# A change to a kernel

A Trainium2 kernel in raw Bass. Each change is traced through the code before it is run; then its result is given, and at the end why.

## The inputs

From the reference program:

~~~python
D_MODEL = 1024
BATCH = 1
SEQ = 1024
DEPTH = 1
DEC_BATCH = 8
DEC_SEQ = 1
PAST_LEN = 8192
PAGE_SIZE = 128
D_MIX = D_MODEL
D_HGRN = D_MIX // 2
D_S5 = D_MIX - D_HGRN
HGRN_HEAD_DIM = 128
HGRN_HEADS = D_HGRN // HGRN_HEAD_DIM
HGRN_CHUNK = 64
S5_GROUP_CH = 16
S5_GROUPS = D_S5 // S5_GROUP_CH
S5_STATE = 64
D_FF = ((8 * D_MODEL // 3 + 127) // 128) * 128
CONV_W = 3
D_IN_PROJ = 4 * D_HGRN + D_S5
ALPHA = (2 * DEPTH) ** 0.25
BETA = (8 * DEPTH) ** -0.25
LN_EPS = 1e-5
RMS_EPS = 1e-6
F_FLOOR = 1e-20
kernel_name = "hymba_hgrn2_s5_convffn_deepnorm_step"
~~~

The reference program's inputs, by name, type and shape:

~~~text
x_prompt: float32 [1, 1024, 1024]
x_sample: float32 [8, 1, 1024]
state_hgrn: float32 [1, 8, 4, 128, 128]
state_s5_re: float32 [1, 8, 32, 64]
state_s5_im: float32 [1, 8, 32, 64]
cache_ffn_conv: float32 [1, 8, 2, 5632]
w_in: float32 [1, 1024, 2560]
hgrn_lb_logits: float32 [1, 512]
hgrn_norm_g: float32 [1, 128]
s5_lambda_re: float32 [1, 32, 64]
s5_lambda_im: float32 [1, 32, 64]
s5_log_dt: float32 [1, 32]
s5_b_re: float32 [1, 32, 64, 16]
s5_b_im: float32 [1, 32, 64, 16]
s5_c_re: float32 [1, 32, 16, 64]
s5_c_im: float32 [1, 32, 16, 64]
s5_d: float32 [1, 512]
w_glu: float32 [1, 512, 512]
w_out: float32 [1, 1024, 1024]
ln1_g: float32 [1, 1024]
ln1_b: float32 [1, 1024]
w_ffn_up: float32 [1, 1024, 5632]
ffn_conv_w: float32 [1, 3, 5632]
ffn_conv_b: float32 [1, 5632]
w_ffn_down: float32 [1, 2816, 1024]
ln2_g: float32 [1, 1024]
ln2_b: float32 [1, 1024]
~~~

## The kernel

This version passes the check below. Parts that the changes do not touch are left out, as marked.

~~~python
import concourse.bass as bass
from concourse import mybir
from contextlib import ExitStack
F32 = mybir.dt.float32
F32R = mybir.dt.float32r
ALU = mybir.AluOpType
ACT = mybir.ActivationFunctionType
P = 128
D = 1024
KD = D // P
TP = 1024
NS = 8
T = TP + NS
NB = 3
CW = T // NB
HEADS = 4
CH = 128
NC = TP // CH
FF = 2816
JT = FF // P
G = 32
GC = G // HEADS
PR = GC // 2
SS = 64
L = 8
NL = TP // L
# ... lines 27 to 43 left out
LEVELS = [1, 2, 4, 8, 16, 32, 64]
# ... lines 45 to 47 left out
HB = CH // 2
# ... lines 49 to 64 left out
Z_AFTER = {1: "z", 2: "zh", 3: "zl"}
LO_BEGIN, LO_END = 11, OUT_N + 2
# ... lines 67 to 72 stand in the diff
    ("v 1 v", "1", "1", "1 v", "3", "1 v 2", "1", ""),
    ("v 1", "1", "1", "1 v", "3", "1 v 2", "1", ""),
    ("v 1", "1", "1", "2", "3", "8", "1", ""),
]
# ... lines 77 to 84 stand in the diff
    o, queue = [], []
    def unit(n, parts=None):
        last = len(rows_of(n)) - 1
# ... lines 88 to 245 left out
KH = KD // 2
# ... lines 247 to 302 left out
    before, user = {}, {}
    for st in STAGES:
# ... lines 305 to 312 left out
class Lane:
    def __init__(self, eng, own):
        self.eng, self.own, self.count, self.last = eng, own, {}, None
    def __call__(self, ins, event=None, by=1):
# ... lines 317 to 320 left out
        sem = self.own if event is None else event
        ins.then_inc(sem, by)
        key = id(sem)
        self.count[key] = self.count.get(key, 0) + by
        self.last = (sem, self.count[key])
# ... lines 326 to 330 left out
def layer(nc, xT, w_units, w_v, w_glu, w_out, w_up, w_dn, s5q, s5p, dskip, lbl, normg, lnp, convp, s0, cache_old,
          yT, hp, s5st, cache_new, hs, cache_row0):
    ctx = ExitStack()
    with ctx:
        def sb(name, shape, dt=F32, c=ctx):
            return c.enter_context(nc.sbuf_tensor(name, shape, dt))
        def sem(name):
            return ctx.enter_context(nc.semaphore(name))
# ... lines 339 to 346 left out
        ones_rms = sb("ones_rms", [P, P])
        ones_ln = sb("ones_ln", [P, P])
        eps_rms, eps_ln = sb("eps_rms", [P, 1]), sb("eps_ln", [P, 1])
        lb, oml, lbt = sb("lb", [P, HEADS]), sb("oml", [P, HEADS]), sb("lbt", [P, 3, HEADS])
        ng, ln_sb = sb("ng", [P, 1]), sb("ln_sb", [P, 4, KD])
        psum = ctx.enter_context(nc.psum_tensor("psum", [P, 8, 512], F32))
# ... lines 353 to 355 left out
        st = [sb(f"st{i}", [P, GC * (NS + NL)], F32, ph1) for i in range(3)]
# ... lines 357 to 359 left out
        TM = sb("TM", [P, GC, P], F32, pa)
        BT = [sb(f"BT{i}", [P, PR, P], F32, pa) for i in range(2)]
        prm = [sb(f"prm{i}", [P, 320], F32, pa) for i in range(2)]
        lam = sb("lam", [P, 3, G // 2], F32, pa)
# ... lines 364 to 370 left out
        KS = sb("KS", [P, 2, P], F32, pa)
# ... lines 372 to 374 left out
        Ysb = sb("Ysb", [P, GC, NS + NL], F32, pa)
# ... lines 376 to 378 left out
        bb = [sb(f"bb{i}", [P, PR, 16], F32, pa) for i in range(2)]
        s5o = sb("s5o", [P, 2, PR, NS + 1], F32, pa)
        ta5, tb5 = sb("ta5", [P, 1024], F32, pa), sb("tb5", [P, 1024], F32, pa)
        WB = [H5[i][:, :, NS + 1:NS + 1 + NL] for i in range(2)]
        pa.close()
# ... lines 384 to 396 stand in the diff
        S_all = sb("S_all", [P, NC + 1, P], F32, pb)
        S0 = sb("S0", [P, NS, P], F32, pb)
        O = sb("O", [P, T], F32, pb)
        VB = sb("VB", [P, NS, P], F32, pb)
        ybuf = sb("ybuf", [P, GC * (NS + NL)], F32, pb)
        sgm = sb("sgm", [P, T], F32, pb)
        zb = [x[:, 0:T] for x in (sgm, *st)]
        ys = [x[:, :].rearrange("p (t n) -> p n t", t=L) for x in (*st, ybuf)]
        pb.close()
# ... lines 406 to 409 left out
        R = sb("R", [P, KD, T])
# ... lines 411 to 419 left out
        RS = sb("RS", [P, T])
        sqacc = RS[:, 0:2 * CW].rearrange("p (i n) -> p i n", i=2)
# ... lines 422 to 427 left out
        hb = [sb(f"hb{i}", [P, T]) for i in range(2)]
        cp = [sb(f"cp{i}", [P, 20]) for i in range(2)]
# ... lines 430 to 435 stand in the diff
        def sems(names):
            return (sem(x) for x in names.split())
        def two(name):
            return [sem(f"{name}{i}") for i in range(2)]
        loaded = two("loaded")
        hi_done, lo_done = sems("hi_done lo_done")
        mm_done = sem("mm_done")
        evac = two("evac")
# ... lines 444 to 450 stand in the diff
        wv_hi, wv_lo, x_used = sems("wv_hi wv_lo x_used")
        st_out = [sem(f"st_out{i}") for i in range(3)]
        prm_in, (lam_in, u_in, t_in) = two("prm_in"), sems("lam_in u_in t_in")
        p_dt, p_e, p_ang, p_sin, wb_ready, ca_ready, k_ready = sems("p_dt p_e p_ang p_sin wb_ready ca_ready k_ready")
        h5_ready, ys_out, s5_full, s5_out = sems("h5_ready ys_out s5_full s5_out")
        fq_in, (sg_in, s0_in, hp_saved, hs_saved) = two("fq_in"), sems("sg_in s0_in hp_saved hs_saved")
        sig_done, sg_done, kf_ready, qp_ready, lv_ready = sems("sig_done sg_done kf_ready qp_ready lv_ready")
# ... lines 458 to 477 stand in the diff
        rs_out = [sem(f"rs_out{i}") for i in range(4)]
        down_evac = sem("down_evac")
        r_saved = two("r_saved")
        t_sum, t_hi, t_lo = sems("t_sum t_hi t_lo")
        block = ctx.enter_context(nc.Block())
        def banks(slot):
            return psum[:, 3 * slot:3 * slot + 3, 0:CW]
        v_all = V[:, :, :].rearrange("p c n -> p (c n)")
        xb = [x[:, 0:T] for x in st] + [v_all[:, T * i:T * i + T] for i in range(X_BUFS - 3)]
# ... lines 487 to 497 left out
        def decay(h, m):
            if m == 1:
                return FZ[h % 2][:, 0:TP]
            return DP[h % 2][:, TP - 2 * TP // m:TP - TP // m]
# ... lines 502 to 507 left out
        def blk(b):
            return slice(CW * b, CW * b + CW)
        def evacuated_last(m, b):
            return last_evac, LAST.index((m, b)) + 1
        def square(n):
            if n >= KD * (NB - 1) + SQ_SLOTS:
                return hb[1][:, blk(n % KD - SQ_SLOTS)]
            return ub[n % SQ_SLOTS // NB][:, blk(n % NB)]
# ... lines 516 to 547 left out
        def t_place(x):
            k0, b = {"T1": (0, 0), "T2": (KH, 1), "T4": (KH, 0), "T3": (0, 1)}[x[:2]]
# ... lines 550 to 575 left out
        def _(sp):
# ... lines 577 to 584 left out
            def store_unit(n):
                sp.wait_ge(*evacuated(n))
                dst = uscr[n] if n < F_N else fscr[n - F_N]
                sp.dma_start(dst, st[n % 3][:, 0:T]).then_inc(st_out[n % 3], 16)
            def load_u(c):
# ... lines 590 to 595 left out
                for s in range(L):
                    sp.dma_start(U[16 * s:16 * s + 16, :, NS:NS + NL], v[:, :, NL * (7 - s):NL * (8 - s)]).then_inc(u_in, 16)
                sp.dma_start(U[16 * 7:16 * 8, :, 0:NS], v[:, :, TP:T]).then_inc(u_in, 16)
# ... lines 599 to 614 stand in the diff
                sp.dma_start(prm[c][:, :], s5p[c]).then_inc(prm_in[c], 16)
            for k in range(X_BUFS, KD):
# ... lines 617 to 619 left out
            for k in range(KD):
                if k == X_BUFS:
# ... lines 622 to 628 stand in the diff
                    if c < DIRECT[0]:
                        store_unit(c)
# ... lines 631 to 635 left out
                    sp.dma_start(prm[(c + 1) % 2][:, :], s5p[c + 1]).then_inc(prm_in[(c + 1) % 2], 16)
                elif kind == "s5_k":
# ... lines 638 to 649 stand in the diff
                    sp.wait_ge(*freed(("s5_y", c, 3)))
                    sp.wait_ge(*freed(("s5_y", c, 2)))
                    sp.dma_start(yscr[c], Ysb[:, :, :].rearrange("p g n -> p (g n)")).then_inc(ys_out, 16)
                elif kind == "hp_load":
                    if c == 0:
                        sp.wait_ge(*filled(("values", NC - 1, "")))
                    elif c >= 2:
                        sp.wait_ge(*filled(("o", c - 2, "s")))
                    for i, dst in enumerate((FZ, Q)):
# ... lines 659 to 662 left out
                    if c:
# ... lines 664 to 667 left out
                        sp.dma_start(SG[(c - 1) % 2][:, :], fscr[n - F_N]).then_inc(sg_in, 16)
# ... lines 669 to 672 left out
                elif kind == "s0_load":
# ... lines 674 to 679 left out
                    sp.dma_start(S0[:, :, :], s0[:, c].rearrange("b d e -> d b e")).then_inc(s0_in, 16)
# ... lines 681 to 685 left out
                elif kind == "save":
                    sp.wait_ge(sn_ready, c + 1)
                    sp.dma_start(hs[:, c].rearrange("b d e -> d b e"), S0[:, :, :]).then_inc(hs_saved, 16)
                    sp.wait_ge(*freed(("kv", c, 1)))
                    sp.dma_start(hp[c], S_all[:, NC, :]).then_inc(hp_saved, 16)
                elif kind == "fin" and step[2] == NB - 1 and c < HEADS - 1:
                    sp.wait_ge(o_full, NB * (c + 1))
                    sp.dma_start(oscr[c], O[:, :]).then_inc(o_out, 16)
                elif kind == "y_load":
                    if c < 3:
# ... lines 696 to 706 stand in the diff
                    for m in range(2, KD):
                        sp.dma_start(WOR[m - 2][:, :], w_out[m]).then_inc(stage_in[m - 2], 16)
                elif kind == "res_load":
# ... lines 710 to 712 left out
                    for m in range(KD):
                        sp.dma_start(R[:, m, :], xT[m]).then_inc(row_in[m], 16)
# ... lines 715 to 739 left out
            def store_cache(j):
                for s in range(2):
                    sp.wait_ge(*full(j, s))
                    sp.dma_start(cache_new[2 * j + s], ub[s][:, TP:2 + T]).then_inc(cache_out[s], 16)
            def residual_in(q, m):
# ... lines 745 to 753 left out
                elif m == 3:
                    sp.wait_ge(a_ready, j + 1)
# ... lines 756 to 767 left out
            for b0, b1 in ((0, 2), (2, NB)):
                sp.wait_ge(x1_hi, KD * b1)
                for m in range(KD):
                    sp.dma_start(rscr[m][:, CW * b0:CW * b1], R[:, m, CW * b0:CW * b1]).then_inc(r_saved[b0 // 2], 16)
            for (kind, j), before, nxt in zip(STAGES[1:], STAGES, STAGES[2:] + [None]):
# ... lines 773 to 805 left out
                else:
# ... lines 807 to 811 left out
                    for m in range(KD):
                        if m >= 4:
                            weights_in(("last", j, m))
                        sp.dma_start(R[:, m, :], rscr[m]).then_inc(row_in[m], 16)
# ... lines 816 to 825 stand in the diff
            for s in range(2):
                sp.wait_ge(cache_out[s], 16 * JT)
        @block.scalar
        def _(act):
# ... lines 830 to 838 left out
            def out_hi(m):
                act.wait_ge(stage_in[m - 2], 16)
                act.wait_ge(*freed(("kv", HEADS - 1, 1)))
# ... lines 842 to 859 left out
            for step in ORDER:
# ... lines 861 to 939 left out
                elif kind == "level" and step[2] >= ACT_LEVEL:
                    l = step[2]
                    hh = LEVELS[l - 1]
                    ps, fr = use(step)
                    act.wait_ge(lv_ready, len(LEVELS) * c + l)
# ... lines 945 to 972 left out
                elif kind == "ms":
# ... lines 974 to 978 left out
                    me(act.activation(KTQ[:, blk(b)], ps[:, 0:CW], ACT.Ln, bias=eps_rms[:, :]), fr)
# ... lines 980 to 986 stand in the diff
                    me(act.activation(XH[:, c, TP:T], ys[c][:, 0:NS, 0], ACT.Copy), g_hi)
# ... lines 988 to 994 stand in the diff
                        act.wait_ge(o_full, NB * c + b + 1)
# ... lines 996 to 1000 left out
                elif kind == "s5_param":
                    act.wait_ge(lam_in, 16)
                    me(act.activation(sm[:, 0, :], lam[:, 2, :], ACT.Exp), p_dt)
# ... lines 1004 to 1033 left out
            def layer_norm1():
# ... lines 1035 to 1037 left out
                for b in range(NB):
# ... lines 1039 to 1050 left out
                    act.wait_ge(var1, b + 1)
# ... lines 1052 to 1061 left out
            def evacuate_tile(j, s):
                if j:
# ... lines 1064 to 1066 left out
                    act.wait_ge(a_lo, j)
# ... lines 1068 to 1073 left out
                act.activation(b3(hb[s][:, :]), banks(s), ACT.Identity, scale=cp[s][:, 2:3], bias=cp[s][:, 3:4]).then_inc(h_full[s], 1)
            def take(j, name, group, s, b, bank):
                act.wait_ge(group_done, group_count(j, group))
                act.wait_ge(conv_done, 2 * (j - 1) + s + 1)
                act.activation(ubq(s, b), psum[:, bank, 0:QW], ACT.Copy).then_inc(piece, 1)
            def tap(j, s):
                act.wait_ge(cp_in[s], 16 * (j + 1))
                if s == 0 and j - 1 == held_row:
                    act.wait_ge(a_ready, j)
                elif s == 0:
                    act.wait_ge(a_lo, j)
# ... lines 1085 to 1087 left out
                act.activation(hb[s][:, :], ub[s][:, 2:2 + T], ACT.Identity, scale=cp[s][:, 2:3], bias=cp[s][:, 3:4]).then_inc(h_full[s], 1)
            def silu(j):
                act.wait_ge(conv_done, 2 * j + 2)
                act.activation(hb[1][:, :], hb[1][:, :], ACT.Silu).then_inc(silu_done, 1)
            def gated_hi(j):
                q = part_of(j)
                act.wait_ge(a_ready, j + 1)
                if q:
                    act.wait_ge(down_done, KD * q)
                act.activation(gated("H", j - PARTS[q][0]), a_row(j), ACT.Copy).then_inc(a_hi, 1)
# ... lines 1098 to 1201 left out
            act.wait_ge(a_lo, JT)
            def squares(b):
                for m in range(KD):
                    act.wait_ge(xc2, KD * b + m + 1)
                    n = KD * b + m - SQ_SLOTS
                    if 0 <= n < KD * (NB - 1) and n % KD < 5:
                        act.wait_ge(sq_used, 4 * (n // KD) + max(n % KD, 1))
                    elif 0 <= n < KD * (NB - 1):
                        act.wait_ge(sq_high, 2 * (NB + n // KD) + max(n % KD - 5, 1))
                    me(act.activation(square(KD * b + m), R[:, m, blk(b)], ACT.Square), sq2)
            def inverse(b):
                act.wait_ge(var2, b + 1)
                me(act.activation(hb[0][:, blk(b)], psum[:, 7, 0:CW], ACT.Ln, bias=eps_ln[:, :]))
# ... lines 1215 to 1221 stand in the diff
            squares(0)
            inverse(0)
# ... lines 1224 to 1227 left out
            act.wait_ge(mean2, NB - 1)
# ... lines 1229 to 1232 left out
        def _(pool):
# ... lines 1234 to 1259 left out
            for step in ORDER:
# ... lines 1261 to 1265 left out
                elif kind == "hp_a" and step[1:] == (0, 0):
                    pool.wait_ge(ys_out, 16 * HEADS)
                    pool.wait_ge(s5_out, 16 * HEADS)
                    me(pool.memset(SC[0][:, :, :], 0.0))
                    me(pool.memset(SC[1][:, :, :], 0.0))
                    me(pool.memset(DG[:, :, :], 0.0))
                    me(pool.memset(S_all[:, 0, :], 0.0), consts)
            def add_squares_x1(b, m):
                pool.wait_ge(sq1, KD * b + m + 1)
                if m > 1:
                    pool.wait_ge(sq1_low, 4 * b + m - 1)
                a = sqacc[:, 0, :]
# ... lines 1278 to 1284 stand in the diff
                    elif b == 0:
# ... lines 1286 to 1295 stand in the diff
                kind, j, x = w
# ... lines 1297 to 1304 left out
            for w in JOBS:
                if w[0] != "combo":
                    if w == ("tile", 1, 1):
                        pool.wait_ge(x1_lo, KD * NB)
                    elif w == ("last", len(PARTS) - 1, 3):
                        pool.wait_ge(a_lo, JT)
                    lo(w)
            def add_squares(b, m):
                pool.wait_ge(sq2, KD * b + m + 1)
                a = sqacc[:, 0, :]
                if m == 1 and b:
                    pool.wait_ge(var2, b)
                pool.tensor_tensor(a, square(KD * b) if m == 1 else a, square(KD * b + m), ALU.add).then_inc(sq_used, 1)
# ... lines 1318 to 1332 stand in the diff
                w_h, w_l = wh[slot][:, k * P:(k + 1) * P], wl[slot][:, k * P:(k + 1) * P]
                for p_, (w, x) in enumerate(((w_h, xh), (w_h, xl), (w_l, xh))):
                    ins = nc.tensor.matmul(psum[:, 3 * slot + b, 0:CW], w, x[:, k, blk(b)],
# ... lines 1336 to 1346 left out
            class Use:
                def __init__(self, name):
# ... lines 1349 to 1351 left out
                    self.ps = psum[:, 6 + self.b, :]
                def done(self, ins):
                    ins.then_inc(fill[self.b], 1)
            def out_rows(i, rows):
                m, b = OUTS[i]
                for k in rows:
                    w_h, w_l = (w[m - 2][:, k * P:(k + 1) * P] for w in (WOH, WOL))
                    for p_, (w, x) in enumerate(((w_h, XH), (w_h, XL), (w_l, XH))):
                        last = nc.tensor.matmul(psum[:, out_bank(i), 0:CW], w, x[:, k, blk(b)],
                                                start=(k == AHEAD[0] and p_ == 0), stop=(k == HEADS - 1 and p_ == 2))
                return last
# ... lines 1363 to 1368 stand in the diff
                    i, s, rows = step[2], c % 2, rows_of(c)
# ... lines 1370 to 1397 left out
                elif kind == "values":
                    cols = slice(c * P, c * P + P)
                    u = Use((kind, c, ""))
                    if c == NC:
                        pe.wait_ge(xs_in, 16)
# ... lines 1403 to 1433 left out
                elif kind == "s5_d":
# ... lines 1435 to 1437 left out
                    for q in (step[2],):
                        for i, x in enumerate(("re", "im")):
# ... lines 1440 to 1445 left out
                                                            start=True, stop=True)
# ... lines 1447 to 1453 stand in the diff
                        o = [[x.ps[:, n * (NS + NL):(n + 1) * (NS + NL)] for x in u] for n in range(len(pairs))]
                        for n, pair in enumerate(pairs):
                            for e, g in enumerate(pair):
                                nc.tensor.matmul(o[n][e], TM[:, g, :], U[:, g, 0:NS + NL], start=(n == 0), stop=False, skip_group_check=True)
                        for n, pair in enumerate(pairs):
                            for i in range(2):
                                for e, g in enumerate(pair):
                                    r, lo = g // 2, SS * e
                                    last = nc.tensor.matmul(o[n][e], CA[i][lo:lo + SS, r, 1:L + 1, :].rearrange("p t j -> p (t j)"),
# ... lines 1463 to 1465 left out
                elif kind == "level":
# ... lines 1467 to 1471 left out
                    else:
                        pe.wait_ge(lv_ready, len(LEVELS) * c + l - 1)
# ... lines 1474 to 1492 left out
                    elif l < len(LEVELS):
                        hh = HB // 2
# ... lines 1495 to 1504 left out
                elif kind == "kt":
                    pe.wait_ge(lv_ready, len(LEVELS) * (c + 1))
# ... lines 1507 to 1512 left out
                elif kind == "kv":
                    for b in range(2):
                        pe.wait_ge(*freed(("kt", c, b)))
# ... lines 1516 to 1520 left out
                elif kind == "o":
                    pe.wait_ge(*freed(("level", c, len(LEVELS))))
                    for b in range(2):
                        pe.wait_ge(*freed(("kv", c, b)))
# ... lines 1525 to 1554 left out
                last.then_inc(out_done, 1)
            def mean_x1(b):
# ... lines 1557 to 1569 stand in the diff
            for bank in range(2):
                pe.wait_ge(free[bank], sum(1 for b, k in USES.values() if b == bank))
# ... lines 1572 to 1616 left out
            def sources(name, k):
# ... lines 1618 to 1621 left out
                k0, b = {"P1": (0, 0), "P2": (KH, 0), "P3": (KH, 1)}[name[:2]]
# ... lines 1623 to 1629 left out
            def up_pair(j, before):
                e = j - PLAIN
                for name, combo in GROUPS:
                    pe.wait_ge(*low_done(("combo", j, combo)))
                    product_of, p = name[:2], int(name[2])
                    if product_of == "P1":
# ... lines 1636 to 1639 left out
                        else:
                            pe.wait_ge(rstd1, NB)
# ... lines 1642 to 1673 left out
            def down(q, before):
                j0, nk = PARTS[q]
                for m in range(KD):
                    pe.wait_ge(*low_done(("down", q, m)))
                    if m == 0:
                        pe.wait_ge(a_lo, j0 + nk)
# ... lines 1680 to 1696 left out
            def group(i, ks):
                m, b = LAST[i]
                bank = LAST_BANKS[i % HELD]
                for k in ks:
                    r = slice(k * P, (k + 1) * P)
                    w_h, w_l = (wh[m][:, r], wl[m][:, r]) if m < 2 else (XH[:, m, r], XL[:, m, r])
                    for p_, (w, x) in enumerate(((w_h, "H"), (w_h, "L"), (w_l, "H"))):
                        last = nc.tensor.matmul(psum[:, bank, 0:CW], w, gated(x, k)[:, blk(b)],
                                                start=(k == 0 and p_ == 0), stop=(k == nk - 1 and p_ == 2))
                if k == nk - 1:
                    last.then_inc(last_done, 1)
            def mean(b):
# ... lines 1709 to 1724 stand in the diff
                    pe.wait_ge(*low_done(("last", q, m)))
                if i == 0:
                    pe.wait_ge(a_lo, held_row)
# ... lines 1728 to 1731 left out
            for k in range(NK, nk):
                pe.wait_ge(a_lo, j0 + k + 1)
                for i in range(HELD):
                    group(i, [k])
            for i in range(HELD, len(LAST)):
# ... lines 1737 to 1748 left out
                elif (m, b) == (6, 1):
# ... lines 1750 to 1759 stand in the diff
            TT, TS, STT = dve.tensor_tensor, dve.tensor_scalar, dve.scalar_tensor_tensor
            def use(name):
                b, k = USES[name]
# ... lines 1763 to 1769 stand in the diff
            me(dve.memset(eps_ln[:, :], LN_EPS), dconsts)
# ... lines 1771 to 1775 left out
            def powers(A, top):
                m, n = 1, A.shape[2]
                while m < top:
                    w = min(m, top - m)
# ... lines 1780 to 1787 left out
            def s5_angle():
                dve.wait_ge(p_dt, 1)
                dve.wait_ge(lam_in, 16)
# ... lines 1791 to 1848 left out
            dve.wait_ge(small_in, 16 * (3 + PR))
# ... lines 1850 to 1858 left out
            def s5_prep(c):
# ... lines 1860 to 1886 left out
                if c == 0:
# ... lines 1888 to 1891 left out
                    for j in range(CH // SB):
                        me(dve.tensor_copy(masks[block_of(j), :, :], wide_masks[block_of(j), :, block_of(j)]))
                for i, op in ((0, ALU.subtract), (1, ALU.add)):
                    me(TT(u0, bj(bb[i][:, :, :]), bt(PWv[:, 0, :, 0:L]), ALU.mult))
                    do(TT(u1, bj(bb[1 - i][:, :, :]), bt(PWv[:, 1, :, 0:L]), ALU.mult))
                    do(TT(WB[i].rearrange("p r (t j) -> p r t j", j=16), u0, u1, op), wb_ready if i else None)
            def s5_k(c):
# ... lines 1899 to 1905 stand in the diff
                r4 = slice(PR * c, PR * c + PR)
# ... lines 1907 to 1909 left out
            def s5_d(c):
                r4 = slice(PR * c, PR * c + PR)
# ... lines 1912 to 1966 left out
            def halves(ap, hh):
                v = ap[:, 0:TP].rearrange("p (b two x) -> p b two x", two=2, x=hh)
                return v[:, :, 0, :], v[:, :, 1, :]
            def hp_a(h, stage):
# ... lines 1971 to 1977 left out
                me(TS(f[:, :], f[:, :], F_FLOOR, None, ALU.max))
                me.sync()
                me(TT(QP[h % 2][:, :], f[:, 0:TP], Q[h % 2][:, 0:TP], ALU.mult))
                me.sync()
                k0, q1 = (halves(x[h % 2], 1)[i][:, :, 0] for i, x in enumerate((K, QP)))
                me(STT(neighbours(h), k0, float(P), q1, ALU.mult, ALU.mult), qp_ready)
            def double(h, m):
                d = decay(h, m).rearrange("p (n two) -> p n two", two=2)
# ... lines 1986 to 1996 stand in the diff
                    extend(h, LEVELS[l - 1])
# ... lines 1998 to 2001 left out
                if l == 0:
                    if h:
                        dve.wait_ge(dg_used, h)
                    me(dve.copy_predicated(DG[:, :, :], masks[:, 0:1, :].to_broadcast([P, NC, SB]),
                                           ps[:, 0:NC * SB].rearrange("p (c n) -> p c n", c=NC)), fr)
                    me.sync()
                    return
                hh = LEVELS[l - 1]
# ... lines 2010 to 2015 left out
            def kv(h):
# ... lines 2017 to 2026 left out
            def vb(h):
# ... lines 2028 to 2121 left out
            def center_x1(b):
                dve.wait_ge(mean1, b + 1)
                for m in range(KD):
                    me(TT(R[:, m, blk(b)], R[:, m, blk(b)], psum[:, 6, 0:CW], ALU.subtract), xc1)
            def add_squares(b):
                a = sqacc[:, 1, :]
                for m in (6, 7):
                    dve.wait_ge(sq1, KD * b + m + 1)
                    if m > 6:
                        dve.wait_ge(sq_high, 2 * b + 1)
                    me(TT(a, square(KD * b + 5) if m == 6 else a, square(KD * b + m), ALU.add), sq_high)
            def scale_x1(b):
# ... lines 2134 to 2136 left out
                dve.wait_ge(rstd1, b + 1)
# ... lines 2138 to 2208 left out
            def gated_lo(j):
                dve.wait_ge(a_hi, j + 1)
                k = j - PARTS[part_of(j)][0]
                TT(gated("L", k), a_row(j), gated("H", k).bitcast(F32), ALU.subtract).then_inc(a_lo, 1)
            def conv(j, s):
# ... lines 2214 to 2218 left out
                STT(h_[:, TP:T], w[:, 12:20], w[:, 1:2], h_[:, TP:T], ALU.mult, ALU.add).then_inc(h0_ready, 1)
                dve.wait_ge(h0_ready, 2 * j + s + 1)
                STT(h_[:, 0:TP], u_[:, 0:TP], w[:, 0:1], h_[:, 0:TP], ALU.mult, ALU.add)
                STT(h_[:, TP:T], w[:, 4:12], w[:, 0:1], h_[:, TP:T], ALU.mult, ALU.add).then_inc(conv_done, 1)
            def gate(j):
# ... lines 2224 to 2226 left out
                TT(a_row(j), hb[0][:, :], hb[1][:, :], ALU.mult).then_inc(a_ready, 1)
            def c11(j, p):
                dve.wait_ge(group_done, group_count(j, f"P2{p}"))
                dve.wait_ge(piece, piece_count(j, f"P1{p}"))
                TT(ubq(0, 2 * p), ubq(0, 2 * p), psum[:, p, 0:QW], ALU.add).then_inc(mix, 1)
            def c22(j, p):
                dve.wait_ge(group_done, group_count(j, f"P7{p}"))
                dve.wait_ge(piece, piece_count(j, f"U4{p}"))
                TT(ubq(1, 2 * p + 1), ubq(1, 2 * p + 1), psum[:, 3 + p, 0:QW], ALU.add).then_inc(mix, 1)
            def c21(j, p):
                dve.wait_ge(group_done, group_count(j, f"P4{p}"))
                dve.wait_ge(piece, piece_count(j, f"U2{p}"))
                TT(ubq(1, 2 * p), ubq(1, 2 * p), psum[:, 3 + p, 0:QW], ALU.add).then_inc(mix, 1)
# ... lines 2240 to 2334 left out
            def center(b):
                dve.wait_ge(mean2, b + 1)
# ... lines 2337 to 2339 left out
            def add_last_squares(b):
                a = sqacc[:, 1, :]
                if b:
                    dve.wait_ge(var2, b)
                for m in (6, 7):
                    dve.wait_ge(sq2, KD * b + m + 1)
                    if m > 6:
                        dve.wait_ge(sq_high, 2 * (NB + b) + 1)
                    TT(a, square(KD * b + 5) if m == 6 else a, square(KD * b + m), ALU.add).then_inc(sq_high, 1)
# ... lines 2349 to 2353 left out
            for i, (m, b) in enumerate(LAST):
# ... lines 2355 to 2359 left out
                elif (m, b) == (5, 1):
                    add_last_squares(0)
# ... lines 2362 to 2366 left out
                elif (m, b) == (3, 2):
                    add_last_squares(1)
# ... lines 2369 to 2375 stand in the diff
            s5_lambda_re, s5_lambda_im, s5_log_dt, s5_b_re, s5_b_im, s5_c_re, s5_c_im, s5_d, w_glu, w_out, ln1_g, ln1_b,
            w_ffn_up, ffn_conv_w, ffn_conv_b, w_ffn_down, ln2_g, ln2_b):
    import numpy as np
    def tiles(w, kt, nt):
        return w.reshape(kt, P, nt, P).transpose(2, 1, 0, 3).reshape(nt, P, kt * P)
# ... lines 2381 to 2388 left out
    s5q = np.stack([per_group(a) for a in (s5_lambda_re[0], s5_lambda_im[0], ldt)]).transpose(2, 0, 1, 3).reshape(P, -1)
# ... lines 2390 to 2424 left out
~~~

## The check

Each version is built for the chip and then run in the instruction-level simulator with its race detector on. The run must end, and the outputs must be finite and agree with the reference within bounds. A version can fail by a data race, a semaphore race, a deadlock, NaN or inf, wrong values, a read of memory that it has not written, or a refusal by the build. The simulator fills memory that was never written with NaN and refuses most reads of bytes that still belong to an earlier tile. The race detector takes semaphore waits and drains, with what follows from them, as order. Queue order serves between TensorE's matmuls and transposes, except in the row-tile case below; on another engine it does not order a compute instruction's write after an earlier compute instruction's read, whatever the distance. It also counts as data races, when nothing orders them, two engines on one PSUM bank and 32-partition quadrant, reads included; two matmuls from different row tiles of one tiling mode into one bank and quadrant; and two Pool instructions in which different Q7 cores both read or both write the same 16 partitions, the cores being counted from each operand's start partition. A wait on an engine's compute instruction covers its earlier compute instructions. Most reads of SBUF or PSUM bytes last written under another tensor's name are refused, padding included.

## Change 1, to the kernel above

~~~diff
--- before.py
+++ after.py
@@ -67,6 +67,7 @@
 LO_AFTER = 2
 X_BUFS = 6
 START = (3, 2)
+WARM = 10
 S5_STEPS = [("s5_prep",), ("s5_k",), ("s5_w", 0), ("s5_w", 1), ("s5_d", 0), ("s5_d", 1), ("s5_y", 0), ("s5_y", 2)]
 S5_SLOTS = [
     ("11", "1", "1", "3", "3", "6 wvl", "1", "1 v"),
@@ -77,8 +78,8 @@
 SLOTS = [
     ("1 1", "2", "2", "2 load+ 1", "2 s0", "sig+ 2 vb", "2 a+ 1", "2 b+"),
     ("2 kt", "1 kv 1", "1 o save 1", "1 ms0 1 load+ ms1", "1 s0 ms2 1", "1 vb sig+ f0 1", "1 f1 a+ 1 y", "f2 2 b+"),
-    ("2 kt x gelu0", "1 kv 1 gelu1", "2 o save gl0", "ms0 1 ms1 gelu2 load+ gl1 gelu3", "1 s0 gl2 ms2 1 q3 gl3", "1 sig+ f0 f1 f2 glu 2", "1 vb a+ 1", "1 b+"),
-    ("1 kt 1", "1 kv 1 mld0", "2 o save", "1 ms0 1 ms1 f0", "1 s0 1 ms2 mld1 f1 f2", "2 z out 2 zh 1 zl mld2 wload", "1 vb mix0 1 ml0 mix1", "1 ml1 mix2 1 ml2"),
+    ("1 kt x gelu0", "1 kv 1 gelu1", "1 o save gl0", "ms0 1 ms1 gelu2 load+ gl1 gelu3", "1 s0 gl2 ms2 q3 gl3", "1 sig+ f0 f1 f2 glu 2", "2 a+ vb 1", "1 b+"),
+    ("1 kt 1", "1 kv 1 mld0", "2 o save", "1 ms0 1 ms1 f0", "1 s0 1 ms2 mld1 f1 f2", "2 z out 2 zh 1 zl mld2 wload", "1 mix0 1 mix1", "1 ml0 vb ml1 mix2 1 ml2"),
 ]
 TAIL = "kt 1 kv 2 o save rload wh2 wl2 2 ms0 1 ms1 1 f30 m30 ms2 1 f31 l30 m31 f32 ahead p30 l31 m32 wh3 l32 p31 p32"
 def order():
@@ -384,13 +385,14 @@
         pb = ExitStack()
         def head(i):
             return {"FZ": sb(f"FZ{i}", [P, T], F32, pb), "Q": sb(f"Q{i}", [P, T], F32, pb),
-                    "SG": sb(f"SG{i}", [P, T], F32, pb), "K": sb(f"K{i}", [P, T], F32, pb),
-                    "QP": sb(f"QP{i}", [P, TP], F32, pb), "DP": sb(f"DP{i}", [P, TP], F32, pb),
+                    "SG": sb(f"SG{i}", [P, T], F32, pb), "QK": sb(f"QK{i}", [P, TP + T], F32, pb),
+                    "DP": sb(f"DP{i}", [P, TP], F32, pb),
                     "SC": sb(f"SC{i}", [P, NC, CH], F32, pb)}
         even = head(0)
-        odd = {x: sb(f"{x}1", [P, NC, CH] if x == "SC" else [P, TP if x in ("QP", "DP") else T], F32, pb)
-               for x in ("K", "FZ", "DP", "QP", "SC", "Q", "SG")}
-        FZ, Q, SG, K, QP, DP, SC = ([even[x], odd[x]] for x in ("FZ", "Q", "SG", "K", "QP", "DP", "SC"))
+        odd = {x: sb(f"{x}1", [P, NC, CH] if x == "SC" else [P, {"DP": TP, "QK": TP + T}.get(x, T)], F32, pb)
+               for x in ("QK", "FZ", "DP", "SC", "Q", "SG")}
+        FZ, Q, SG, QK, DP, SC = ([even[x], odd[x]] for x in ("FZ", "Q", "SG", "QK", "DP", "SC"))
+        QP, K = [x[:, 0:TP] for x in QK], [x[:, TP:TP + T] for x in QK]
         KTQ = sb("KTQ", [P, T], F32, pb)
         KT = KTQ[:, 0:TP].rearrange("p (c n) -> p c n", c=NC)
         DG = sb("DG", [P, NC, SB], F32, pb)
@@ -430,6 +432,7 @@
         uscr = nc.dram_tensor("uscr", [HEADS, P, T], F32).ap()
         fscr = nc.dram_tensor("fscr", [3 * HEADS, P, T], F32).ap()
         yscr = nc.dram_tensor("yscr", [HEADS, P, GC * (NS + NL)], F32).ap()
+        kscr = nc.dram_tensor("kscr", [HEADS, 32, PR, 2 * P], F32).ap()
         vscr = nc.dram_tensor("vscr", [NS, 512], F32).ap()
         oscr = nc.dram_tensor("oscr", [HEADS, P, T], F32).ap()
         rscr = nc.dram_tensor("rscr", [KD, P, T], F32).ap()
@@ -444,7 +447,7 @@
         fill, free = two("fill"), two("free")
         act_own, dve_own, pool_own = sems("act_own dve_own pool_own")
         small_in, consts, dconsts, lbd, lbe = sems("small_in consts dconsts lbd lbe")
-        xs_in = sem("xs_in")
+        xs_in, ks_out = sem("xs_in"), sem("ks_out")
         row_in = [sem(f"row_in{i}") for i in range(KD)]
         w0_in, w0_hi, w0_lo = sems("w0_in w0_hi w0_lo")
         x_hi, x_lo = sems("x_hi x_lo")
@@ -458,20 +461,21 @@
         sf_ready, sq_ready, rms_e, o_full, o_out = sems("sf_ready sq_ready rms_e o_full o_out")
         vs_out, vb_in, sn_ready = sems("vs_out vb_in sn_ready")
         dg_used = sem("dg_used")
-        y_in = [sem(f"y_in{i}") for i in range(HEADS)]
+        ab_rows_in = [sem(f"ab_rows_in{i}") for i in range(HEADS)]
         g_hi, g_lo = sems("g_hi g_lo")
         z_ready, z_hi, z_lo, m_hi, m_lo = sems("z_ready z_hi z_lo m_hi m_lo")
-        oa_in = [sem(f"oa_in{i}") for i in range(HEADS - 1)]
         stage_in = [sem(f"stage_in{m}") for m in range(KD - 2)]
         wo_hi, wo_lo, out_done, out_evac = sems("wo_hi wo_lo out_done out_evac")
         acc1, mean1, xc1, sq1, sq1_low, sq_high = sems("acc1 mean1 xc1 sq1 sq1_low sq_high")
+        sq1_all, sq2_all = sems("sq1_all sq2_all")
         var1, rstd1, t1, x1_hi, x1_lo, y_out = sems("var1 rstd1 t1 x1_hi x1_lo y_out")
         last_done, last_evac = sems("last_done last_evac")
         racc2, mean2, xc2, sq2, sq_used = sems("racc2 mean2 xc2 sq2 sq_used")
         var2, rstd2, t2, y_ready = sems("var2 rstd2 t2 y_ready")
+        y_last = sem("y_last")
         cp_in, cache_out = two("cp_in"), two("cache_out")
         halo, u_full, h0_ready, conv_done, silu_done = sems("halo u_full h0_ready conv_done silu_done")
-        a_ready, a_hi, a_lo, row0_out = sems("a_ready a_hi a_lo row0_out")
+        a_ready, a_hi, a_lo = sems("a_ready a_hi a_lo")
         w_hi, c_lo, w_lo, w_sum = sems("w_hi c_lo w_lo w_sum")
         tile_done, group_done, down_done, piece, mix = sems("tile_done group_done down_done piece mix")
         h_full = two("h_full")
@@ -599,16 +603,16 @@
                 sp.dma_start(U[0:16, :, NS + NL:UC], v[:, :, TP:T]).then_inc(u_in, 16)
             load_x(0)
             sp.dma_start(raw[0][:, half_w[0]], w_units[0][:, half_w[0]]).then_inc(w0_in, 16)
-            sp.dma_start(lam[:, :, :].rearrange("p f n -> p (f n)"), s5q).then_inc(lam_in, 16)
             load_x(1)
             sp.dma_start(raw[0][:, half_w[1]], w_units[0][:, half_w[1]]).then_inc(loaded[0], 16)
             load_x(2)
             load_weights(1, 1, w_units[1], KD * P)
+            sp.dma_start(lam[:, :, :].rearrange("p f n -> p (f n)"), s5q).then_inc(lam_in, 16)
             for k in range(3, X_BUFS):
                 load_x(k)
             for src, dst in ((lbl, lbt[:, 0, :]), (normg, ng[:, :]), (lnp, ln_sb[:, :, :])):
                 sp.dma_start(dst, src).then_inc(small_in, 16)
-            sp.wait_ge(dconsts, 1)
+            sp.wait_ge(dconsts, 2)
             for r in range(PR):
                 sp.dma_start(dk[32 * r:32 * r + 16, :, :], dskip.rearrange("j (c r q) -> r j c q", r=PR, q=2)[r]).then_inc(small_in, 16)
             for c in range(2):
@@ -622,7 +626,7 @@
                     sp.wait_ge(x_lo, KD)
                 sp.dma_start(V[:, k, :], w_v[k]).then_inc(row_in[k], 16)
             sp.dma_start(XS[:, :, :], xT[:, :, TP:T].rearrange("k p n -> p k n")).then_inc(xs_in, 16)
-            sp.dma_start(cache_row0, cache_old[:, 1, :]).then_inc(row0_out, 16)
+            sp.dma_start(cache_row0, cache_old[:, 1, :]).then_inc(y_out, 16)
             for step in ORDER:
                 kind, c = step[0], step[1]
                 if kind == "unit":
@@ -638,12 +642,13 @@
                     load_u(c)
                 elif kind == "s5_d" and step[2] == 0:
                     sp.wait_ge(k_ready, 2 * (c + 1))
+                    sp.dma_start(kscr[c].rearrange("x r n -> r x n"), KS[:, :, :].rearrange("p q n -> p (q n)")).then_inc(ks_out, 16)
                     if c:
                         sp.wait_ge(*filled(("s5_y", c - 1, 3)))
+                    sp.wait_ge(ks_out, 16 * (c + 1))
+                    v = kscr[c].rearrange("x r (q n) -> x (r q) n", q=2)
                     for s in range(L):
-                        for r in range(PR):
-                            sp.dma_start(TM[16 * (7 - s):16 * (8 - s), 2 * r:2 * r + 2, 16 * s:P],
-                                         KS[32 * r:32 * r + 16, :, 0:P - 16 * s]).then_inc(t_in, 16)
+                        sp.dma_start(TM[16 * (7 - s):16 * (8 - s), :, 16 * s:P], v[0:16, :, 0:P - 16 * s]).then_inc(t_in, 16)
                 elif kind == "s5_y" and step[2] == 2:
                     sp.wait_ge(s5_full, c + 1)
                     sp.dma_start(s5st[c], s5o[:, :, :, :]).then_inc(s5_out, 16)
@@ -696,11 +701,11 @@
                         sp.wait_ge(*stored(c, DIRECT[0]))
                     v = yscr[c].rearrange("(t j) (g n) -> j g t n", j=16, g=GC)
                     for g in range(GC):
-                        sp.dma_start((*st, ybuf)[c][16 * g:16 * g + 16, :].rearrange("p (t n) -> p t n", t=L), v[:, g]).then_inc(y_in[c], 16)
+                        sp.dma_start((*st, ybuf)[c][16 * g:16 * g + 16, :].rearrange("p (t n) -> p t n", t=L), v[:, g]).then_inc(ab_rows_in[c], 16)
                 elif kind == "mix_load":
                     sp.wait_ge(z_lo, c + 1)
                     sp.wait_ge(o_out, 16 * (c + 1))
-                    sp.dma_start(zb[c], oscr[c]).then_inc(oa_in[c], 16)
+                    sp.dma_start(zb[c], oscr[c]).then_inc(ab_rows_in[c], 16)
                 elif kind == "out_load":
                     sp.wait_ge(o_full, NB * (HEADS - 1))
                     sp.wait_ge(*filled(("o", HEADS - 2, "s")))
@@ -816,10 +821,12 @@
                     store_cache(JT - 1)
             for b in range(NB):
                 for m in range(KD):
-                    sp.wait_ge(y_ready, KD * b + m + 1)
+                    if b == NB - 1 and m >= KD - 2:
+                        sp.wait_ge(y_last, m - KD + 3)
+                    else:
+                        sp.wait_ge(y_ready, KD * b + m + 1)
                     sp.dma_start(yT[m][:, blk(b)], R[:, m, blk(b)]).then_inc(y_out, 16)
-            sp.wait_ge(y_out, 16 * KD * NB)
-            sp.wait_ge(row0_out, 16)
+            sp.wait_ge(y_out, 16 * (KD * NB + 1))
             sp.wait_ge(s5_out, 16 * HEADS)
             sp.wait_ge(hp_saved, 16 * HEADS)
             sp.wait_ge(hs_saved, 16 * HEADS)
@@ -980,7 +987,7 @@
                     me.sync()
                     me(act.activation(KTQ[:, blk(b)], KTQ[:, blk(b)], ACT.Exp, scale=-0.5), rms_e)
                 elif kind == "gelu":
-                    act.wait_ge(y_in[c], 16 * GC)
+                    act.wait_ge(ab_rows_in[c], 16 * GC)
                     if c == 0:
                         act.wait_ge(x_used, 1)
                     me(act.activation(XH[:, c, 0:TP].rearrange("p (n t) -> p n t", t=L), ys[c][:, NS:NS + NL, :], ACT.Copy))
@@ -988,7 +995,7 @@
                 elif kind == "mix":
                     act.wait_ge(mm_done, OUT_N)
                     if c < HEADS - 1:
-                        act.wait_ge(oa_in[c], 16)
+                        act.wait_ge(ab_rows_in[c], 16 * (GC + 1))
                         me(act.activation(XH[:, c, :], zb[c], ACT.Copy), m_hi)
                     else:
                         b = step[2]
@@ -1215,7 +1222,7 @@
                 me.sync()
                 me(act.activation(hb[0][:, blk(b)], hb[0][:, blk(b)], ACT.Exp, scale=-0.5), rstd2)
             def affine(b):
-                for m in range(KD):
+                for m in range(KD if b < NB - 1 else KD - 2):
                     act.wait_ge(t2, KD * b + m + 1)
                     me(act.activation(R[:, m, blk(b)], R[:, m, blk(b)], ACT.Identity,
                                       scale=ln_sb[:, 2, m:m + 1], bias=ln_sb[:, 3, m:m + 1]), y_ready)
@@ -1278,7 +1285,8 @@
                 pool.tensor_tensor(a, square(KD * b) if m == 1 else a, square(KD * b + m), ALU.add).then_inc(sq1_low, 1)
             for b in range(NB):
                 acc = hb[1][:, blk(b)]
-                for m in range(1, KD - 1):
+                top = KD - 1 if b < NB - 1 else KD - 2
+                for m in range(1, top + 1):
                     if m > 1:
                         pool.wait_ge(out_evac, (KD - 2) * b + m - 1)
                         me.sync(summed)
@@ -1286,10 +1294,13 @@
                         pool.wait_ge(*evacuated(OUT_N))
                         pool.wait_ge(*evacuated(OUT_N + 1))
                     summed = me(pool.tensor_tensor(acc, R[:, 0, blk(b)] if m == 1 else acc, R[:, m, blk(b)], ALU.add),
-                                acc1 if m == KD - 2 else None)
+                                acc1 if m == top else None)
                     if b and m == 2:
                         for k in range(1, 5):
                             add_squares_x1(b - 1, k)
+                        pool.wait_ge(sq1_low, 4 * b)
+                        pool.wait_ge(sq_high, 2 * b)
+                        pool.tensor_tensor(sqacc[:, 0, :], sqacc[:, 0, :], sqacc[:, 1, :], ALU.add).then_inc(sq1_all, 1)
             for k in range(1, 5):
                 add_squares_x1(NB - 1, k)
             def lo(w):
@@ -1318,15 +1329,18 @@
                 pool.wait_ge(sq_used, 4 * b + m)
             for b in range(NB):
                 acc = hb[1][:, blk(b)]
-                for m in range(1, KD - 1):
+                top = KD - 2 if b else KD - 1
+                for m in range(1, top + 1):
                     pool.wait_ge(*evacuated_last(m, b))
                     if m > 1:
                         me.sync(summed)
                     summed = me(pool.tensor_tensor(acc, R[:, 0, blk(b)] if m == 1 else acc, R[:, m, blk(b)], ALU.add),
-                                racc2 if m == KD - 2 else None)
+                                racc2 if m == top else None)
                     if b and m == 3 - b:
                         for k in range(1, 5):
                             add_squares(b - 1, k)
+                        pool.wait_ge(sq_high, 2 * (NB + b))
+                        pool.tensor_tensor(sqacc[:, 0, :], sqacc[:, 0, :], sqacc[:, 1, :], ALU.add).then_inc(sq2_all, 1)
         @block.tensor
         def _(pe):
             def product(slot, k, xh, xl, b, first, last):
@@ -1363,6 +1377,9 @@
             def first_needs(k):
                 half0 = k < KD // 2
                 return (((x_hi, k + 1), (w0_hi, 1) if half0 else (hi_done, 1)), ((x_lo, k + 1),), ((w0_lo, 1) if half0 else (lo_done, 1),))
+            pe.wait_ge(dconsts, 1)
+            for i in range(WARM):
+                nc.tensor.matmul(psum[:, 7, 0:P], ones_rms[:, :], ones_ln[:, :], start=True, stop=True)
             for step in ORDER:
                 kind, c = step[0], step[1]
                 if kind == "part":
@@ -1447,7 +1464,7 @@
                             u.done(last)
                 elif kind == "s5_y":
                     pe.wait_ge(h5_ready, c + 1)
-                    pe.wait_ge(t_in, 16 * L * PR * (c + 1))
+                    pe.wait_ge(t_in, 16 * L * (c + 1))
                     for q in (step[2],):
                         u = [Use((kind, c, q + e)) for e in range(2)]
                         pairs = list(zip(Y_GROUPS[q], Y_GROUPS[q + 1]))
@@ -1557,13 +1574,21 @@
                 pe.wait_ge(acc1, b + 1)
                 if b:
                     pe.wait_ge(xc1, KD * b)
+                if b < NB - 1:
+                    nc.tensor.matmul(psum[:, 6, 0:CW], ones_ln[:, :], hb[1][:, blk(b)], start=True, stop=True).then_inc(mean1, 1)
+                    return
                 nc.tensor.matmul(psum[:, 6, 0:CW], ones_ln[:, :], hb[1][:, blk(b)], start=True, stop=False)
                 pe.wait_ge(out_evac, 6 * (b + 1))
                 nc.tensor.matmul(psum[:, 6, 0:CW], ones_ln[:, :], R[:, KD - 1, blk(b)], start=False, stop=True).then_inc(mean1, 1)
             def variance_x1(b):
+                if b < NB - 1:
+                    pe.wait_ge(sq1_all, b + 1)
+                    if b:
+                        pe.wait_ge(rstd1, b)
+                    nc.tensor.matmul(psum[:, 7, 0:CW], ones_ln[:, :], sqacc[:, 0, :], start=True, stop=True).then_inc(var1, 1)
+                    return
                 pe.wait_ge(sq1_low, 4 * (b + 1))
-                if b:
-                    pe.wait_ge(rstd1, b)
+                pe.wait_ge(rstd1, b)
                 nc.tensor.matmul(psum[:, 7, 0:CW], ones_ln[:, :], sqacc[:, 0, :], start=True, stop=False)
                 pe.wait_ge(sq_high, 2 * (b + 1))
                 nc.tensor.matmul(psum[:, 7, 0:CW], ones_ln[:, :], sqacc[:, 1, :], start=False, stop=True).then_inc(var1, 1)
@@ -1709,16 +1734,17 @@
                 pe.wait_ge(racc2, b + 1)
                 if b:
                     pe.wait_ge(xc2, KD * b)
+                if b == 0:
+                    nc.tensor.matmul(psum[:, 6, 0:CW], ones_ln[:, :], hb[1][:, blk(b)], start=True, stop=True).then_inc(mean2, 1)
+                    return
                 nc.tensor.matmul(psum[:, 6, 0:CW], ones_ln[:, :], hb[1][:, blk(b)], start=True, stop=False)
                 pe.wait_ge(*evacuated_last(KD - 1, b))
                 nc.tensor.matmul(psum[:, 6, 0:CW], ones_ln[:, :], R[:, KD - 1, blk(b)], start=False, stop=True).then_inc(mean2, 1)
             def variance(b):
-                pe.wait_ge(sq_used, 4 * (b + 1))
+                pe.wait_ge(sq2_all, b + 1)
                 if b:
                     pe.wait_ge(rstd2, b)
-                nc.tensor.matmul(psum[:, 7, 0:CW], ones_ln[:, :], sqacc[:, 0, :], start=True, stop=False)
-                pe.wait_ge(sq_high, 2 * (NB + b + 1))
-                nc.tensor.matmul(psum[:, 7, 0:CW], ones_ln[:, :], sqacc[:, 1, :], start=False, stop=True).then_inc(var2, 1)
+                nc.tensor.matmul(psum[:, 7, 0:CW], ones_ln[:, :], sqacc[:, 0, :], start=True, stop=True).then_inc(var2, 1)
             for i in range(HELD):
                 m, b = LAST[i]
                 if b == 0:
@@ -1750,10 +1776,11 @@
                     variance(0)
             mean(NB - 1)
             pe.wait_ge(rstd2, NB - 1)
-            for m in range(KD):
+            for m in range(KD - 3):
                 pe.wait_ge(sq2, KD * (NB - 1) + m + 1)
-                last = nc.tensor.matmul(psum[:, 7, 0:CW], ones_ln[:, :], square(KD * (NB - 1) + m), start=(m == 0), stop=(m == KD - 1))
-            last.then_inc(var2, 1)
+                nc.tensor.matmul(psum[:, 7, 0:CW], ones_ln[:, :], square(KD * (NB - 1) + m), start=(m == 0), stop=False)
+            pe.wait_ge(sq_high, 4 * NB)
+            nc.tensor.matmul(psum[:, 7, 0:CW], ones_ln[:, :], sqacc[:, 1, :], start=False, stop=True).then_inc(var2, 1)
         @block.vector
         def _(dve):
             me = Lane(dve, dve_own)
@@ -1763,7 +1790,7 @@
                 dve.wait_ge(fill[b], k + 1)
                 return psum[:, 6 + b, :], (free[b], k + 1)
             me(dve.memset(ones_rms[:, :], 1.0 / P))
-            me(dve.memset(ones_ln[:, :], 1.0 / D))
+            me(dve.memset(ones_ln[:, :], 1.0 / D), dconsts)
             me(dve.memset(eps_rms[:, :], RMS_EPS))
             me(dve.memset(dk[:, :, :], 0.0))
             me(dve.memset(psum[:, 6:8, 0:P], 0.0))
@@ -1899,7 +1926,7 @@
                 for q in range(2):
                     ps, fr = use(("s5_k", c, q))
                     if c:
-                        dve.wait_ge(t_in, 16 * L * PR * c)
+                        dve.wait_ge(ks_out, 16 * c)
                     me(dve.tensor_copy(KS[:, q, :], ps[:, 0:P]), fr)
                     me.sync()
                     do(STT(KS[:, q, 0:16], eye16[:, :], dk[:, c, q:q + 1], KS[:, q, 0:16], ALU.mult, ALU.add), k_ready)
@@ -1986,11 +2013,9 @@
                 me(TT(decay(h, 2 * m), d[:, :, 0], d[:, :, 1], ALU.mult))
                 me.sync()
             def extend(h, hh):
-                d = decay(h, hh).rearrange("p (n two) -> p n two", two=2)
-                d0, d1 = (d[:, :, i:i + 1].to_broadcast([P, TP // (2 * hh), hh]) for i in range(2))
-                k0, q1 = halves(K[h % 2], hh)[0], halves(QP[h % 2], hh)[1]
-                me(TT(k0, k0, d1, ALU.mult))
-                me(TT(q1, q1, d0, ALU.mult), lv_ready)
+                d = decay(h, hh).rearrange("p (n two) -> p two n", two=2).unsqueeze(3).to_broadcast([P, 2, TP // (2 * hh), hh])
+                q1_k0 = QK[h % 2][:, hh:hh + 2 * (TP - hh)].rearrange("p (i b x) -> p i b x", i=2, x=hh)[:, :, 0::2, :]
+                me(TT(q1_k0, q1_k0, d, ALU.mult), lv_ready)
             def level(h, l):
                 if l >= ACT_LEVEL:
                     dve.wait_ge(*filled(("level", h, l)))
@@ -2369,7 +2394,12 @@
                 elif (m, b) == (4, 2):
                     scale(1)
             center(NB - 1)
+            add_last_squares(NB - 1)
             scale(NB - 1)
+            for m in range(KD - 2, KD):
+                dve.wait_ge(t2, KD * (NB - 1) + m + 1)
+                r = R[:, m, blk(NB - 1)]
+                me(TS(r, r, ln_sb[:, 2, m:m + 1], ln_sb[:, 3, m:m + 1], ALU.mult, ALU.add), y_last)
 _OUTS = [((KD, P, T), "yT"), ((HEADS, P, P), "hp"), ((HEADS, P, 2, PR, NS + 1), "s5st"),
          ((2 * JT, P, 2 + NS), "cache_new"), ((NS, HEADS, P, P), "hs"), ((NS, 2 * FF), "cache_row0")]
 def _layout(x_prompt, x_sample, state_hgrn, state_s5_re, state_s5_im, cache_ffn_conv, w_in, hgrn_lb_logits, hgrn_norm_g,
~~~

### Trace

1. The diff, hunk by hunk.
   - Constants and SLOTS: `WARM = 10`; row 3 of SLOTS changes its digits and the place of `vb`, row 4 only the places of `vb` and `ml0`.
   - Phase b buffers: QP and K become halves of one tensor `QK`.
   - DRAM: new `kscr`.
   - Semaphores: new `ks_out`, `ab_rows_in`, `sq1_all`, `sq2_all`, `y_last`; `y_in`, `oa_in` and `row0_out` go.
   - SP: `lam` is loaded later, `dconsts` is waited to 2, `cache_row0` counts on `y_out`, KS goes through `kscr` to TM, the last two y rows wait on `y_last`.
   - ACT: `ab_rows_in` waits; `affine` is shorter for the last block.
   - Pool: the sums take row 7 for some blocks; `sqacc` halves are added.
   - PE: ten warm matmuls into PSUM bank 7; one-matmul means and variances.
   - DVE: `ones_ln` now raises `dconsts`; the KS wait changes; `extend` becomes one multiply; the last square sum and affine rows are added.

2. SLOTS. Row 3 digits summed 2+2+2+1+2+3+2+1 = 15 and now sum 1+2+1+1+1+3+3+1 = 13. Row 4 stays at 2+2+2+2+2+5+2+2 = 19. What `order()` does with the two units left lies in left-out lines, so this stays undecided.

3. QK layout. Sizes are T + TP = 1032 + 1024 columns, as QP and K had together, so no growth. In `extend` the slice starts at hh and holds 2(TP−hh) columns; `i=0` starts at QP column hh, and `i=1` at hh + TP − hh = TP, the first column of K.
   - hh = 1: 1023 blocks of one column, every second gives 512 = TP/2.
   - hh = 8: 127 blocks, every second gives 64.
   - hh = 64: 15 blocks, every second gives 8; the last QP block is columns 960 to 1024, inside QP.
   The factor is `"p (n two) -> p two n"`, so `i=0` (q1) gets the even element and `i=1` (k0) the odd, as the removed `TT(q1, q1, d0...)` and `TT(k0, k0, d1...)` had. One `lv_ready` increment per level remains. This closes on the index arithmetic.

4. KS to TM. `KS[32r+x, q, n]` goes to `kscr[c][x, r, q*P+n]`, and is read as `(r q)`, so group 2r+q matches the old `2 * r:2 * r + 2`. The read waits `ks_out, 16 * (c + 1)`, which is the full completion of the write; the Trainium skill's DMA page says that the full increment means the data has landed. DVE waits `ks_out, 16 * c` before it overwrites KS. `t_in` rises 16·8 per head, and PE waits `16 * L * (c + 1)`. The source has shape [128, 256] and the destination [4, 32, 256], with equal element order; whether the builder accepts that cannot be read from the printed lines.

5. Shared semaphores. Does a `mix_load` increment of `ab_rows_in[c]` meet the gelu wait of 16·GC? `mix_load` waits `z_lo, c + 1`, and z is made from the gelu rows, so the load should come after the wait; the wait of `16 * (GC + 1)` then needs all nine DMAs. The printed final wait on `y_out` is 16·25, which 24 blocks plus `cache_row0` supply. Eight semaphores go (4 + 3 + 1) and eight come (4 + 1 + 2 + 1). These counts close.

6. Warm matmuls. PE runs:
   `pe.wait_ge(dconsts, 1)`, then ten times
   `nc.tensor.matmul(psum[:, 7, 0:P], ones_rms[:, :], ones_ln[:, :], start=True, stop=True)`.
   Are the operands written? The first `dconsts` increment is on `me(dve.memset(ones_ln[:, :], 1.0 / D), dconsts)`, and `ones_rms` is the instruction before it, which a wait on the engine covers. The operands close; the output does not yet.

7. Who else writes bank 7 at that time? DVE continues after that increment with, in order:
   `me(dve.memset(eps_rms[:, :], RMS_EPS))`,
   `me(dve.memset(dk[:, :, :], 0.0))`,
   `me(dve.memset(psum[:, 6:8, 0:P], 0.0))`,
   `me(dve.memset(eps_ln[:, :], LN_EPS), dconsts)`.
   The third writes banks 6 and 7, columns 0 to 127, on all 128 partitions: exactly the bytes of bank 7 that each warm matmul writes. PE has passed at `dconsts` = 1; the memset is covered only by `dconsts` = 2, which PE does not wait for before the matmuls.

8. Could another order exist? The four DVE lines stand together with no wait on a PE event, and the warm matmuls carry no increment, so DVE cannot be waiting for them. From PE's side the only wait printed right before the loop is value 1. Left-out lines of the PE block before `step` loops are function definitions around `product` and `out_rows`; a wait there on a DVE event would be odd, given that the added wait asks for 1. The left-out body of `Lane.__call__` likely waits, if at all, only for the DVE's own or other past events, not for the warm matmuls.
   So PE writes and a DVE write meet on bank 7, all four quadrants, with nothing between them. The Trainium skill's PSUM page states that TensorE writes and VectorE writes in one bank and quadrant at once raise `PSUM_COLLISION`, and that semaphores must guard by bank and quadrant. The check counts the pair as a data race regardless of timing.

9. Remaining places: the mean chains. For b < 2 in x1, `top` = 7 and the wait `out_evac` is 6b+6 before row 7 is added, then one matmul uses `hb[1]`. For b = 2, `top` = 6 and row 7 is multiplied separately. In the last norm b = 0 has `top` = 7 and b = 1, 2 have 6 with the extra matmul. Every row is counted once.

10. Variances. For b = 1, 2 Pool waits `sq1_low, 4 * b` and `sq_high, 2 * b` before it adds the halves of `sqacc`, then `sq1_all` = b lets `variance_x1(b - 1)` run. In the second norm `sq_used` to 4(b−1)+4 is waited inside `add_squares`, and `sq_high, 2 * (NB + b)` is 8, 10. For the last block squares 0 to 4 go in one at a time, and `sq_high, 4 * NB` = 12 = 2·(3+2+1) covers 5, 6 and 7 in `sqacc[:, 1, :]`. `variance(b)` is not used for b = 2 in the printed lines.

11. Last affine. ACT does rows 0 to 5, raising `y_ready` to 22; DVE does 6 and 7, raising `y_last` to 1 and 2. SP waits `m - KD + 3` = 1 and 2 there. DVE waits `t2` for each row before the write. No gap shows.

12. Weighing. The undecided points are the two units dropped from SLOTS, the DMA shape of KS, and left-out waits. The fault that printed lines settle is the pair in bank 7: the warm matmuls start on `dconsts` = 1, while the DVE memset of `psum[:, 6:8, 0:P]` comes after that increment. It stands at the very start of the program, on every schedule. The forecast is a data race on PSUM bank 7; a build refusal over the KS copy is the main alternative.

Verdict before the run: it fails with a data race (chance of passing: 7 in 100).

### Result

The version failed with a data race.

~~~text
PsumBankConflict: PSUM bank conflict (core 0): PE WRITE(psum) and the earlier DVE WRITE(psum) both use PSUM bank 7, partitions 0-31, and nothing orders them: the earlier instruction is DVE instruction #5 and engine PE is only synchronized with DVE instructions through #2.
Prior Instruction I-13373 : DVE Memset out=[dt.float32@psum_set+3072:[[4096, 128], [512, 2], [1, 128]]] mode=Const constant=0  update:S[dve_own]++1
Current Instruction I-3625 :  PE Matmult wait:S[dconsts]>=1 out=[dt.float32@psum_set+3584:[[4096, 128], [1, 128]]] in=[dt.float32@ones_ln_set:[[128, 128], [1, 128]], dt.float32@ones_rms_set:[[128, 128], [1, 128]]] start_tensor_calc=True stop_tensor_calc=True tile_size=(128, 128) tile_position=(0, 0) 
~~~

## Trying a fix

Step 7 found it: the message's DVE #5 is the memset of `psum[:, 6:8, 0:P]`, and #2 is the `ones_ln` memset behind `S[dconsts]>=1`. The repair tried here puts #5 under count 1; moving it there also covers PE's later uses of banks 6 and 7.

~~~diff
--- before.py
+++ after.py
@@ -1791,8 +1791,8 @@
                 return psum[:, 6 + b, :], (free[b], k + 1)
             me(dve.memset(ones_rms[:, :], 1.0 / P))
+            me(dve.memset(psum[:, 6:8, 0:P], 0.0))
             me(dve.memset(ones_ln[:, :], 1.0 / D), dconsts)
             me(dve.memset(eps_rms[:, :], RMS_EPS))
             me(dve.memset(dk[:, :, :], 0.0))
-            me(dve.memset(psum[:, 6:8, 0:P], 0.0))
             me(dve.memset(eps_ln[:, :], LN_EPS), dconsts)
             def do(ins, event=None):
~~~

Count 1 of `dconsts` now covers both operands and the PSUM memset; `dk` stays under count 2, so no count moves. The warm matmuls leave 1/1024 in bank 7 instead of zero, which is finite, and later uses of the bank leave other residue anyway. The larger risk is a second fault hidden behind this early stop: the changed SLOTS, the `kscr` path or a left-out wait on `dconsts`. Chance of passing: 83 in 100.

The patched version passed the check.

The run confirms that with the PSUM memset ahead of the first `dconsts` increment the wait orders it before the warm matmuls: a cure for the fault; the patched version was not run on a chip. A wait for `dconsts` = 2 before the warm loop would serve too. No run tested the change's other hunks alone.

## Why change 1 failed

The rule that decides comes from the check and the PSUM page: accesses by two engines to one bank and quadrant must be ordered. Before the change no warm matmul existed, and the only printed `dconsts` increment came after the PSUM memset, so a wait for it covered that write.

A chip is open to the same harm: the Trainium skill's PSUM page states that hardware does not arbitrate, and that colliding VectorE writes are mostly dropped. The hazard needs the two to overlap in time.

The trace in hindsight. Steps 6 to 8 decided it.

The patched version keeps every other hunk of the change, so its pass in the simulator settles the doubts of step 2 (the two units dropped from SLOTS) and step 4 (whether the KS copy through `kscr` is accepted) for the check. Step 8 rested partly on a guess about left-out lines: that no wait on DVE is hidden in the PE block ahead of the warm matmuls, and that `Lane.__call__` does not make DVE wait for them. The message's "nothing orders them" and "only synchronized with DVE instructions through #2" confirm it. Step 5 rested on an inference that `z_lo` follows gelu, through lines left out; the pass agrees with it.

To carry over. When matmuls are added on TensorE, even ones whose result nobody reads, check their output against every other engine's accesses to the same bank and quadrants, and see that each is ordered before or after them. A wait that covers only the writes of the operands does not order a later write to the output bank by the same engine.
